# A change to a kernel

A Trainium2 kernel in Tile. Each change is traced through the code before it is run; then its result is given, and at the end why.

## The inputs

From the reference program:

~~~python
D_MODEL = 1024
BATCH = 1
SEQ = 512
DEPTH = 1
CHUNK = 64
GMLP_GROUPS = 8
GMLP_GROUP_DIM = 64
GMLP_WIDTH = GMLP_GROUPS * GMLP_GROUP_DIM
GMLP_BLOCK = 128
DIFF_HEADS = 8
DIFF_QK_DIM = 64
DIFF_V_DIM = 2 * DIFF_QK_DIM
DIFF_QK_WIDTH = DIFF_HEADS * 2 * DIFF_QK_DIM
DIFF_WIDTH = DIFF_HEADS * DIFF_V_DIM
Q_BLOCK = 128
N_GROUPS = 4
EXPERTS_PER_GROUP = 8
N_EXPERTS = N_GROUPS * EXPERTS_PER_GROUP
EXPERT_TOPK = 2
EXPERT_HIDDEN = 512
DISPATCH_BLOCK = 256
ALPHA = (2.0 * DEPTH) ** 0.25
BETA = (8.0 * DEPTH) ** -0.25
LN_EPS = 1e-5
RMS_EPS = 1e-5
OFF_U = 0
OFF_V = OFF_U + GMLP_WIDTH
OFF_Q = OFF_V + GMLP_WIDTH
OFF_K = OFF_Q + DIFF_QK_WIDTH
OFF_VAL = OFF_K + DIFF_QK_WIDTH
OFF_GA = OFF_VAL + DIFF_WIDTH
OFF_GB = OFF_GA + D_MODEL
IN_WIDTH = OFF_GB + D_MODEL
kernel_name = 'hybrid_gmlp_diffattn_hmoe_deepnorm'
~~~

The reference program's inputs, by name, type and shape:

~~~text
x: float32 [1, 512, 1024]
w_in: float32 [1, 1024, 6144]
b_in: float32 [1, 6144]
sg_ln_g: float32 [1, 512]
sg_ln_b: float32 [1, 512]
sg_w: float32 [1, 8, 128, 128]
sg_b: float32 [1, 8, 128]
w_branch_a: float32 [1, 512, 1024]
lam_q1: float32 [1, 64]
lam_k1: float32 [1, 64]
lam_q2: float32 [1, 64]
lam_k2: float32 [1, 64]
subln_g: float32 [1, 128]
w_branch_b: float32 [1, 1024, 1024]
w_out: float32 [1, 1024, 1024]
ln1_g: float32 [1, 1024]
ln1_b: float32 [1, 1024]
w_group: float32 [1, 1024, 4]
b_group: float32 [1, 4]
w_expert: float32 [1, 1024, 32]
b_expert: float32 [1, 32]
w_gate: float32 [1, 32, 1024, 512]
w_up: float32 [1, 32, 1024, 512]
w_down: float32 [1, 32, 512, 1024]
ln2_g: float32 [1, 1024]
ln2_b: float32 [1, 1024]
~~~

## The kernel

This version passes the check below. Parts that the changes do not touch are left out, as marked.

~~~python
import math
from contextlib import ExitStack
import concourse.bass as bass
import concourse.tile as tile
from concourse import mybir
from concourse.bass import ds
from concourse._compat import with_exitstack
F32 = mybir.dt.float32
F32R = mybir.dt.float32r
BF = mybir.dt.bfloat16
F16 = mybir.dt.float16
I32 = mybir.dt.int32
U32 = mybir.dt.uint32
AF = mybir.ActivationFunctionType
OP = mybir.AluOpType
AX = mybir.AxisListType.X
PS = bass.MemoryType.PSUM
T = 512
D = 1024
NT = 4
HEADS = 8
E = 32
FF = 512
CAP = 64
ALPHA = 2.0 ** 0.25
# ... lines 26 to 32 left out
def dram(ap, offset, dims):
    return bass.AP(tensor=ap.tensor, offset=ap.offset + offset, ap=dims)
@with_exitstack
def hybrid_block(ctx: ExitStack, tc: tile.TileContext, x, w_in, b_in, sg_ln_g, sg_ln_b, sg_w, sg_b,
                 w_branch_a, lam_q1, lam_k1, lam_q2, lam_k2, subln_g, w_branch_b, w_out,
                 ln1_g, ln1_b, w_group, b_group, w_expert, b_expert, w_gate, w_up, w_down,
# ... lines 39 to 41 left out
    V, S, G, P = nc.vector, nc.scalar, nc.gpsimd, nc.tensor
# ... lines 43 to 51 left out
    G.affine_select(out=ident, in_=ident, pattern=[[-1, 128]], compare_op=OP.not_equal, fill=1.0,
                    base=0, channel_multiplier=1)
    eps_c = const.tile([128, 1], F32, name="eps_c")
    G.memset(eps_c, EPS)
    def bcast(pool, src, off, n, name, **kw):
        t = pool.tile([128, n], F32, name=name, **kw)
        G.dma_start(t, dram(src, off, [[0, 128], [1, n]]))
# ... lines 59 to 65 left out
    def slot(tag, dtype=F32, shape=(128, 4, 512)):
# ... lines 67 to 86 left out
    def split(src, hi, lo):
        S.copy(hi, src)
        V.tensor_sub(lo, src, hi.bitcast(F32))
# ... lines 90 to 92 left out
    def wload(parts):
        raw = big.tile([128, 2, 512], F32, name="wraw", tag="raw", bufs=2)
        c = 0
        for src, row0, ld, col0, n in parts:
            nc.sync.dma_start(raw[:, :, c:c + n], dram(src, row0 * ld + col0, [[ld, 128], [128 * ld, 2], [1, n]]))
            c += n
        return raw
    def wsplit(raw, nsplit=3):
        w = slot(f"W{wcount[0] % nsplit}", F32R, [128, 2] + list(raw.shape[1:]))
        wcount[0] += 1
        split(raw, w[:, 0], w[:, 1])
# ... lines 104 to 108 left out
    for i in range(2):
        big.tile([128, 2, 512], F32, name="wraw", tag="raw", bufs=2)
# ... lines 111 to 115 left out
    def load_x(d):
        t = O[d // 4][:, d % 4].rearrange("p (t c) -> p t c", t=NT)
        nc.sync.dma_start(t, dram(x, d * 128, [[D, 128], [128 * D, NT], [1, 128]]))
# ... lines 119 to 135 left out
    G.iota(dist, pattern=[[-1, 512]], base=384, channel_multiplier=1, allow_small_or_imprecise_dtypes=True)
# ... lines 137 to 143 left out
    G.dma_start(brow[0:48, :], dram(b_in, 0, [[128, 48], [1, 128]]))
# ... lines 145 to 147 left out
    def bias_columns():
# ... lines 149 to 151 left out
        V.tensor_scalar(sub8, bcol[:, 48:49], 1.0 - LAM_INIT, None, op0=OP.mult)
# ... lines 153 to 155 left out
    for i, src in enumerate((lam_q1, lam_k1, lam_q2, lam_k2)):
        G.dma_start(lq[:, i, :], dram(src, 0, [[0, 128], [1, 64]]))
    def lambda_value():
        lscr, lsum, lexp = lbuf[:, 256:320], lbuf[:, 320:322], lbuf[:, 322:324]
        for i in range(2):
            V.scalar_tensor_tensor(lscr, lq[:, 2 * i], 1.0, lq[:, 2 * i + 1], op0=OP.mult, op1=OP.mult,
                                   accum_out=lsum[:, i:i + 1])
        S.activation(lexp, lsum, AF.Exp)
        V.tensor_scalar(lam, lexp[:, 0:1], lexp[:, 1:2], LAM_INIT, op0=OP.subtract, op1=OP.add)
# ... lines 165 to 172 left out
    def unit_load(i):
# ... lines 174 to 176 left out
        if isinstance(parts, int):
            u, k4 = divmod(parts, 8)
            uraw[i] = big.tile([128, 4, 256], F32, name="wraw", tag="raw", bufs=2)
            nc.sync.dma_start(uraw[i], dram(w_in, k4 * 512 * 6144 + OFF_VAL + u * 256,
# ... lines 181 to 204 left out
    def start_qk(acc, xs):
# ... lines 206 to 218 left out
        cs = [slice(c * 128, (c + 1) * 128) for c in range(4)]
        for kk in range(2):
            for c in range(4):
                for i in range(2):
                    P.matmul(acc[c], lhsT=hi[:, kk, cs[c]], rhs=xT[kk][i], start=kk == 0 and i == 0, stop=False)
# ... lines 224 to 230 left out
            for c in range(4):
                P.matmul(acc[c], lhsT=lo[:, kk, cs[c]], rhs=xT[kk][0], start=False, stop=False)
            step()
    def project_qk(u):
        acc = [bank("acc") for _ in range(4)]
        xs = {}
        for k2 in range(4):
# ... lines 238 to 249 left out
            for c in range(4):
                for kk in range(2):
                    k = 2 * k2 + kk
                    cs = slice(c * 128, (c + 1) * 128)
                    mm3(acc[c], hi[:, kk, cs], lo[:, kk, cs], xT[k][0], xT[k][1], k == 0, k == 7)
# ... lines 255 to 260 left out
    def take_qk(u, c, ps):
# ... lines 262 to 270 left out
        V.scalar_tensor_tensor(lo, ps, b, hi.bitcast(F32), op0=OP.add, op1=OP.subtract)
# ... lines 272 to 277 left out
        for dst, src in moves:
            nc.sync.dma_start(dst.bitcast(F32), src.bitcast(F32))
    def project_v(u):
# ... lines 281 to 283 left out
        raw = [bank("acc") for _ in range(2)]
        for k4 in range(2):
            hi, lo = unit(6 * u + 4 + k4)
            for t in range(NT):
                ts = slice(t * 128, (t + 1) * 128)
                o = raw[t // 2][:, (t % 2) * 256:(t % 2) * 256 + 256]
# ... lines 290 to 295 left out
                if k4 == 1 and t % 2:
                    t2 = t // 2
                    vf = qp.tile([128, 2, 256], F32, name="vf", bufs=1)
                    V.tensor_tensor(vf, raw[t2].rearrange("p (t c) -> p t c", t=2),
                                    bv[:, None, :].to_broadcast([128, 2, 256]), op=OP.add)
# ... lines 301 to 304 left out
    def head_bias(h):
        if h < HEADS:
            biases[h] = ap.tile([128, 512], F32, name="bias", tag="bias")
            G.tensor_scalar(biases[h], dist, -8.0 * 2.0 ** -(h + 1), None, op0=OP.mult)
    o32 = []
    def head_steps(base, h, QS, K1, kl, vh, vl, at_once=False):
# ... lines 311 to 313 left out
        def scores(qt):
# ... lines 315 to 323 left out
            for c in range(2):
                j = qt * 2 + c
                V.tensor_tensor_reduce(ee[qt][c], sp[c][:, :nk], biases[h][:, 512 - nk:], -0.125, 3e38, op0=OP.add,
# ... lines 327 to 332 left out
        def weights(qt):
            j, ra = slice(qt * 2, qt * 2 + 2), small["ra"]
            V.reciprocal(ra[:, j], small["sm"][:, j])
            V.tensor_scalar(ra[:, qt * 2 + 1:qt * 2 + 2], ra[:, qt * 2 + 1:qt * 2 + 2], lam, -1.0, op0=OP.mult, op1=OP.mult)
# ... lines 337 to 339 left out
        def differ(qt):
            ra = small["ra"]
            V.scalar_tensor_tensor(ee[qt][0], ee[qt][0], ra[:, qt * 2:qt * 2 + 1], ee[qt][1], op0=OP.mult, op1=OP.add)
        def transposed(g):
# ... lines 344 to 348 left out
            for i, (qt, kt) in enumerate(blocks):
# ... lines 350 to 354 left out
        def values():
# ... lines 356 to 358 left out
            for kt, g, c0, n in plan:
                for i, (l, r) in enumerate(((vh, 0), (vh, 1), (vl, 0))):
# ... lines 361 to 378 left out
        for i, qt in enumerate((3, 2, 1, 0)):
            plan += [(i + n, f(g, qt)) for n, g in ((4, differ), (3, scale), (2, weights), (1, exps))]
        for i, g in enumerate((2, 1, 0)):
# ... lines 382 to 395 left out
    def sublayer_norm(o32, pm):
# ... lines 397 to 404 left out
        V.scalar_tensor_tensor(hsel, hw[:, 0], 0.0, hw[:, 1], op0=OP.is_equal, op1=OP.add)
# ... lines 406 to 414 left out
        V.scalar_tensor_tensor(rms, rinv[:, 0], low[:, 1:2], rinv[:, 1], op0=OP.mult, op1=OP.add)
        on = []
        for h in range(HEADS):
            pb = bank("w")
            P.matmul(pb, lhsT=hsel[:, h], rhs=rms, start=True, stop=True)
            on.append(gp.tile([128, T], F32, name="on", bufs=2))
            V.scalar_tensor_tensor(on[h], o32[h], sub8, pb, op0=OP.mult, op1=OP.mult)
# ... lines 422 to 438 left out
    def project_uv(part, dst, manual):
# ... lines 440 to 451 left out
        for t in range(NT):
            V.tensor_tensor(dst[:, t], acc[t], buv, op=OP.add)
# ... lines 454 to 497 left out
    def norm_stats(pool, src, nchunk, name):
        st = pool.tile([128, nchunk, 6], F32, name=name + "st", bufs=2)
        for i in range(nchunk):
            V.bn_stats(st[:, i], src[:, i * 512:(i + 1) * 512])
        return norm_finish(pool, st, name)
    def norm_finish(pool, st, name):
        mv = pool.tile([128, 2], F32, name=name + "mv", bufs=2)
        V.bn_aggr(mv, st)
        rstd = pool.tile([128, 1], F32, name=name + "rstd", bufs=2)
        S.activation(rstd, mv[:, 1:2], AF.Sqrt, bias=eps_c)
        V.reciprocal(rstd, rstd)
        return mv[:, 0:1], rstd
    for t in range(NT):
        mean, rstd = norm_stats(gp, vv[:, t], 1, "sg")
        V.scalar_tensor_tensor(vv[:, t], vv[:, t], mean, sgg, op0=OP.subtract, op1=OP.mult)
        V.scalar_tensor_tensor(vv[:, t], vv[:, t], rstd, sgb, op0=OP.mult, op1=OP.add)
        split(vv[:, t], vvh[:, t], vvl[:, t])
    for g in range(8):
        pm = bank("w")
        gs = slice(g * 64, (g + 1) * 64)
        po = pm[:, :256].rearrange("p (n c) -> p n c", n=4)
        mm3(po, wsT[g // 4][0][:, g % 4], wsT[g // 4][1][:, g % 4], vvh[:, :, gs], vvl[:, :, gs], True, True)
        V.scalar_tensor_tensor(vv[:, :, gs], po, bs[:, g:g + 1], uu[:, :, gs], op0=OP.add, op1=OP.mult)
    for f in range(4):
        pt = bank("w")
        for t in range(NT):
            P.transpose(pt[:, t * 128:(t + 1) * 128], vv[:, t, f * 128:(f + 1) * 128], ident)
        split(pt, *zT[f])
    if "zT" in dbg:
        for f in range(4):
            nc.sync.dma_start(dbg["zT"][f], zT[f][0].bitcast(F32))
            nc.sync.dma_start(dbg["zTl"][f], zT[f][1].bitcast(F32))
    gm.close()
    g1.close()
    late2 = mkpool(ctx, "late2", "right")
    hp = mkpool(ctx, "hp", "left")
    h = [hp.tile([128, D], F32, name=f"h{t}") for t in range(NT)]
    sTp = mkpool(ctx, "sTp", "left")
    S_ = [slot(f"S{i}", F32R) for i in range(4)]
    sT = [(S_[f // 2][:, 2 * (f % 2)], S_[f // 2][:, 2 * (f % 2) + 1]) for f in range(8)]
    slot("E1")
    slot("E2")
    mv = mkpool(ctx, "mv", "left")
    p4 = ExitStack()
    rp0 = mkpool(p4, "rp0", "left")
    rq = mkpool(p4, "rq", "left")
    rz = mkpool(p4, "rz", "left")
    p3 = ExitStack()
    rp1 = mkpool(p3, "rp1", "left")
    def big4(i, name, shape=(128, 2, T)):
        return (rp1 if i else rp0).tile(list(shape), F32, name=name, tag=f"t{i}")
    big4(0, "part")
    LA = rq.tile([128, NT, 40], F32, name="LA")
    M8 = rq.tile([128, NT, 2, 8], F32, name="M8")
    wb = rq.tile([128, NT, E], F32, name="wb")
# ... lines 553 to 562 stand in the diff
        order += [(p, c) for p in (NP - 2, NP - 1) for c in range(*cs)]
    where = {pc: i for i, pc in enumerate(order)}
    def chunk_load(dst, i, kk):
        p, c = order[i]
        if c < 8:
            src = dram((w_gate, w_up)[c // 4], (2 * p * D + 256 * (c % 4) + 128 * kk) * FF,
                       [[FF, 128], [D * FF, 2], [1, FF]])
        elif p < NP - 1 or c < 10:
            src = dram(w_down, (2 * p * FF + 256 * (c % 2) + 128 * kk) * D + 512 * ((c - 8) // 2),
                       [[D, 128], [FF * D, 2], [1, 512]])
        else:
            for j in range(2):
                nc.sync.dma_start(dst[:, j].rearrange("p (k c) -> p k c", k=4),
                                  dram(w_down, (2 * p + j) * FF * D + 512 + 256 * (c - 10) + 128 * kk,
                                       [[D, 128], [128 * D, 4], [1, 128]]))
            return
        nc.sync.dma_start(dst, src)
    held = {}
    def halves(tag):
        if tag not in held:
            if tag == "raw":
                held[tag] = [big.tile([128, 2, 512], F32, name="craw", tag="raw", bufs=2) for _ in range(2)]
            elif tag == "F1":
                held[tag] = [slot(tag, F32, (128, 2, 512))]
            else:
                c = slot(tag, F32, (128, 2, 2, 512))
                held[tag] = [c[:, kk] for kk in range(2)]
        return held[tag]
    def load_half(i, kk):
        if (i, kk) not in loaded:
            loaded.add((i, kk))
            if i not in chunks:
                chunks[i] = [None, None]
            if i == 1:
                chunks[i][kk] = halves(("F1", "raw")[kk])[kk]
            else:
                chunks[i][kk] = halves(ring_at(i) if i else "F0")[kk]
            chunk_load(chunks[i][kk], i, kk)
    def load_chunks(i0, i1):
        for i in range(i0, min(i1, 12 * (E // 2))):
            for kk in range(2):
                load_half(i, kk)
    def chunk(p, r, j, k):
        return chunks[where[p, r + k // 2]][k % 2][:, j]
    front = [(w_in, k2 * 256, 6144, OFF_GB, 512) for k2 in range(3, 4)]
    for n in range(2):
        if n:
            front += [(w_in, k2 * 256, 6144, OFF_GB + 512, 512) for k2 in range(4)]
        front += [(w_branch_b, k2 * 256, 1024, n * 512, 512) for k2 in range(4)]
        front += [(w_branch_a, k2 * 256, 1024, n * 512, 512) for k2 in range(2)]
        front += [(w_in, k2 * 256, 6144, OFF_GA + n * 512, 512) for k2 in range(4)]
    w_out0 = len(front)
    front += [(w_out, (v % 4) * 256, 1024, (v // 4) * 512, 512) for v in range(8)]
    raws, units = {}, {}
    def front_load(i):
        if i < len(front):
            raws[i] = wload([front[i]])
            c = i - w_out0 + 10
            if 5 <= c < 15:
                load_chunks(c, c + 1)
    def front_split(i):
        if i < len(front):
            v = i - w_out0
# ... lines 626 to 632 stand in the diff
        front_load(i + 4)
        return units[i]
    desc = const.tile([128, 32], F32, name="desc")
    G.iota(desc, pattern=[[-1, 32]], base=32, channel_multiplier=0, allow_small_or_imprecise_dtypes=True)
    eid = const.tile([128, E], F32, name="eid")
    G.iota(eid, pattern=[[1, E]], base=0, channel_multiplier=0, allow_small_or_imprecise_dtypes=True)
    grp = const.tile([128, E], F32, name="grp")
    G.iota(grp.rearrange("p (g e) -> p g e", g=4), pattern=[[1, 4], [0, 8]], base=0, channel_multiplier=0,
           allow_small_or_imprecise_dtypes=True)
    io1 = const.tile([128, CAP], F32, name="io1")
    G.iota(io1, pattern=[[1, CAP]], base=1, channel_multiplier=0, allow_small_or_imprecise_dtypes=True)
    ones_b = const.tile([128, 128], BF, name="ones_b")
    G.memset(ones_b, 1.0)
    tri = const.tile([128, 128], BF, name="tri")
    G.affine_select(out=tri, in_=ones_b, pattern=[[1, 128]], compare_op=OP.is_gt, fill=0.0, base=0,
                    channel_multiplier=-1)
    sel = const.tile([128, NT, E], BF, name="sel")
    identb = const.tile([128, 128], F16, name="identb")
    V.tensor_copy(identb, ident)
    aux = const.tile([128, NT, E // 2, 8], F16, name="aux")
    for t in range(NT):
        G.memset(aux[:, t, :, 1], float(128 * t))
    G.iota(aux[:, :, :, 0], pattern=[[0, NT], [0, E // 2]], base=1, channel_multiplier=1,
           allow_small_or_imprecise_dtypes=True)
    wr = rz.tile([128, 8, 72], F32, name="wr")
    G.memset(wr, 0.0)
    nc.sync.dma_start(wr[:, :, 32:36], dram(w_group, 0, [[4, 128], [512, 8], [1, 4]]))
    nc.sync.dma_start(wr[:, :, 0:32], dram(w_expert, 0, [[32, 128], [128 * 32, 8], [1, 32]]))
    tmp = big4(2, "tmp")[:, 0]
    gbr, ones_f, br = tmp[0:16, 0:128], tmp[:, 128:256], tmp[:, 256:292]
    G.dma_start(gbr[0:8], dram(ln1_g, 0, [[128, 8], [1, 128]]))
    G.dma_start(gbr[8:16], dram(ln1_b, 0, [[128, 8], [1, 128]]))
    G.dma_start(br[:, 32:36], dram(b_group, 0, [[0, 128], [1, 4]]))
    G.dma_start(br[:, 0:32], dram(b_expert, 0, [[0, 128], [1, 32]]))
    G.memset(ones_f, 1.0)
    rc_ = rq.tile([128, 36], F32, name="rc")
    gbc = const.tile([128, 3, 8], F32, name="gbc")
    def fold_router():
# ... lines 671 to 673 left out
        V.tensor_scalar(gbc[:, 1], gbc[:, 0], 1.0 / HSCALE, None, op0=OP.mult)
        V.tensor_copy(gbc[:, 2], pgb[:, 8:16])
        V.tensor_tensor(wr[:, :, 36:72], wr[:, :, 0:36], gbc[:, 2, :, None].to_broadcast([128, 8, 36]), op=OP.mult)
        V.tensor_tensor(wr[:, :, 0:36], wr[:, :, 0:36], gbc[:, 0, :, None].to_broadcast([128, 8, 36]), op=OP.mult)
    def router_sums():
# ... lines 679 to 683 left out
        V.scalar_tensor_tensor(wc, psc[:, None, 0:36].to_broadcast([128, 8, 36]), -1.0 / D, wc, op0=OP.mult, op1=OP.add)
    def fm_product(us, rhs, tag, done=None, between={}):
        acc = [bank(tag) for _ in range(4)]
        for k2, u in enumerate(us):
            hi, lo = u if isinstance(u, tuple) else front_unit(u)
            for c in range(4):
                cs = slice(c * 128, (c + 1) * 128)
                for kk in range(2):
                    k = 2 * k2 + kk
                    mm3(acc[c], hi[:, kk, cs], lo[:, kk, cs], rhs[k][0], rhs[k][1], k == 0, k == len(rhs) - 1)
# ... lines 694 to 702 left out
        at = 11 * n
# ... lines 704 to 706 left out
            V.tensor_mul(pc[c], pc[c], ps)
        fm_product(range(at, at + 4) if n else gate_units + [units[0]], xT, "acc", gate_b)
        at += 4 if n else 1
        yield
        fm_product(range(at, at + 4), oT, "w", branch_b)
        prod = fm_product(range(at + 4, at + 6), zT, "acc", None, between)
        sgt = big4(2, "sg")
        def gate_a(c, ps):
            sg = sgt[:, c % 2]
            S.activation(sg, ps, AF.Sigmoid, bias=bcol[:, 32 + 4 * n + c:33 + 4 * n + c])
            V.tensor_mul(sg, sg, prod[c])
            hi, lo = sT[4 * n + c]
            G.tensor_add(pc[c], pc[c], sg)
            later(2, lambda: S.copy(hi, pc[c]))
            later(3, lambda: V.tensor_sub(lo, pc[c], hi.bitcast(F32)))
        fm_product(range(at + 6, at + 10), xT, "w", gate_a)
    front_load(0)
    front_split(0)
    front_load(1)
    front_load(2)
    first = branches(0, {(0, 1): fold_router, (1, 1): router_sums})
    next(first)
    front_split(1)
    front_load(3)
    front_split(2)
    front_load(4)
    with tc.manual_schedule():
        for _ in first:
            pass
        load_chunks(2, 5)
        for t in range(NT):
            nc.sync.dma_start(h[t], x[0, t * 128:(t + 1) * 128, :])
        for _ in branches(1, {}):
            pass
    p3.close()
# ... lines 742 to 754 stand in the diff
        ts = slice(t * 128, (t + 1) * 128)
        for kk in range(2):
            k = 2 * (v % 4) + kk
            mm3(acc[t], sT[k][0][:, ts], sT[k][1][:, ts], hi[:, kk], lo[:, kk], k == 0, k == 7)
    def residual(acc, n, t):
        hn = h[t][:, n * 512:(n + 1) * 512]
        V.scalar_tensor_tensor(hn, hn, ALPHA, acc[t], op0=OP.mult, op1=OP.add)
    def stats(n, t):
        V.bn_stats(st1[t][:, n], h[t][:, n * 512:(n + 1) * 512])
    def transposes(n, t):
        pt = bank("acc")
        for i in range(4):
            P.transpose(pt[:, i * 128:(i + 1) * 128], h[t][:, n * 512 + i * 128:n * 512 + (i + 1) * 128], ident)
        if n:
            hT = rx.tile([128, 4, 128], F32, name="hT1")
        else:
            if t % 2 == 0:
                hTs[t // 2] = big4(0, "hT", (128, 2, 4, 128))
            hT = hTs[t // 2][:, t % 2]
        S.copy(hT, pt.rearrange("p (a b) -> p a b", a=4))
        return hT
    def logits_mm(n, t):
        pl = bank("acc")
        if n:
            P.matmul(pl[:, :36], lhsT=ident, rhs=LA[:, t, :36], start=True, stop=False)
        for d in range(4):
            P.matmul(pl[:, :36], lhsT=(hT1 if n else hT0)[t][:, d], rhs=wr[:, 4 * n + d, 0:36], start=not n and d == 0,
                     stop=d == 3)
        return pl
    def logits0(t):
        V.tensor_copy(LA[:, t, :36], logits_mm(0, t)[:, :36])
    def choose(t, pl, rstd):
        L, m8, o1 = LA[:, t], M8[:, t], O1[:, t]
        V.scalar_tensor_tensor(L[:, :36], pl[:, :36], rstd, rc_, op0=OP.mult, op1=OP.add)
        if "L" in dbg:
# ... lines 790 to 792 left out
        V.max(out=m8[:, 0], in_=L[:, 32:40])
        V.max_index(out=i8[:, 0], in_max=m8[:, 0], in_values=L[:, 32:40])
        V.tensor_scalar(M, grp, i8[:, 0, 0:1], -BIG, op0=OP.not_equal, op1=OP.mult)
        V.tensor_add(M, M, L[:, 0:32])
        V.max(out=m8[:, 1], in_=M)
        V.max_index(out=i8[:, 1], in_max=m8[:, 1], in_values=M)
        V.tensor_scalar(o1, eid, i8[:, 1, 0:1], None, op0=OP.is_equal)
        V.scalar_tensor_tensor(sel[:, t], eid, i8[:, 1, 1:2], o1, op0=OP.is_equal, op1=OP.add)
# ... lines 801 to 806 left out
    def rank(t, pr):
        V.scalar_tensor_tensor(RS[:, t], pr[:, :E], 1.0, sel[:, t], op0=OP.add, op1=OP.mult)
        V.tensor_tensor(oh0[:, t].rearrange("p (e s) -> p e s", e=2), io1[:, None, :].to_broadcast([128, 2, CAP]),
                        RS[:, t, 0:2, None].to_broadcast([128, 2, CAP]), op=OP.is_equal)
    def evacuate(pg, first=False):
        shape = (128, 8, 128)
        xe = big4(0, "xe", shape) if first else mv.tile(list(shape), F32, name="xe", tag="xh")
        for d in (3,4,0,5,1,6,2,7) if first else range(8):
            src = pg[d // 4][:, (d % 4) * 128:(d % 4 + 1) * 128]
            g, b = gbc[:, 0 if first else 1, d:d + 1], gbc[:, 2, d:d + 1]
            if d < 4:
                S.activation(xe[:, d], src, AF.Identity, bias=b, scale=g)
            else:
                V.tensor_scalar(xe[:, d], src, g, b, op0=OP.mult, op1=OP.add)
# ... lines 821 to 831 left out
    def gate_weights():
        gs, w1, w2 = [gw[:, i] for i in range(3)]
        V.tensor_reduce(gs, gx[:, :, 0:4], axis=AX, op=OP.add)
        ex = gx[:, :, 4]
        V.scalar_tensor_tensor(w1, ex, 1.0, gs, op0=OP.add, op1=OP.mult)
# ... lines 837 to 845 left out
        V.tensor_scalar(ax[:, :, :, 0], wv, WSCALE, None, op0=OP.mult)
        V.scalar_tensor_tensor(rv, wv, WSCALE, ax[:, :, :, 0], op0=OP.mult, op1=OP.subtract)
        V.tensor_copy(ax[:, :, :, 1], rv)
        V.tensor_sub(ax[:, :, :, 2], rv, ax[:, :, :, 1])
    mvs, rstds = {}, {}
    def aggregate1(t):
        mvs[t] = rq.tile([128, 2], F32, name="l1mv", bufs=2)
        V.bn_aggr(mvs[t], st1[t])
        rstds[t] = rq.tile([128, 1], F32, name="l1rstd", bufs=2)
        S.activation(rstds[t], mvs[t][:, 1:2], AF.Sqrt, bias=eps_c)
    def inverse1(t):
        V.reciprocal(rstds[t], rstds[t])
    def norm1(t):
        nb = rq.tile([128, 1], F32, name="l1nb", bufs=2)
        V.tensor_scalar(nb, mvs[t][:, 0:1], rstds[t], -1.0, op0=OP.mult, op1=OP.mult)
        S.activation(h[t], h[t], AF.Identity, bias=nb, scale=rstds[t])
    with tc.manual_schedule():
        S.activation(warm, eps_c, AF.Sqrt)
        load_chunks(0, 1)
        load_half(1, 0)
        acc0 = [bank("acc") for _ in range(NT)]
        for v in range(4):
            front_unit(w_out0 + v)
            for t in range(NT):
                out_proj(acc0, v, t)
                step()
        acc1 = [bank("w") for _ in range(NT)]
        front_split(w_out0 + 6)
        for t in range(NT):
            out_proj(acc1, 4, t)
            residual(acc0, 0, t)
            stats(0, t)
        front_split(w_out0 + 7)
        for t in range(NT):
            out_proj(acc1, 5, t)
            hT0[t] = transposes(0, t)
            if t:
# ... lines 883 to 889 stand in the diff
            rank(t, rank_mm(t))
        for t in range(NT):
            out_proj(acc1, 6, t)
            if t:
                hT1[t - 1] = transposes(1, t - 1)
                norm1(t - 1)
            else:
                logits0(NT - 1)
            out_proj(acc1, 7, t)
            if t:
                pl[t - 1] = logits_mm(1, t - 1)
            residual(acc1, 1, t)
            stats(1, t)
            aggregate1(t)
            if t == 2:
                oh0 = rx.tile([128, NT, CAP * 2], F32, name="oh0")
            if t >= 2:
                rank_of(t - 2)
            if t:
                choose(t - 1, pl[t - 1], rstds[t - 1])
            inverse1(t)
        load_chunks(18, 22)
        t = NT - 1
        pg = [bank("w"), bank("w")]
        hT1[t] = transposes(1, t)
        norm1(t)
        gather0_mm(pg, 0)
        pl[t] = logits_mm(1, t)
        rank_of(t - 1)
        choose(t, pl[t], rstds[t])
        gather0_mm(pg, 1)
        gather0_mm(pg, 2, range(4))
        rank_of(t)
        gather0_mm(pg, 2, range(4, 8))
        gather0_mm(pg, 3)
        xe = evacuate(pg, True)
        gate_exps()
    def gate_up(p, xe, filler=None):
        pg, pu = bank("acc"), bank("acc")
        for o, base in ((pg, 0), (pu, 4)):
            ks = range(8) if p or base else (3,4,5,0,1,6,2,7)
            for k in ks:
                if filler and base and k % 2:
                    filler(k // 2)
                for j in range(2):
                    P.matmul(o[j * 64:(j + 1) * 64, :], lhsT=xe[:, k, j * 64:(j + 1) * 64],
                             rhs=chunk(p, base, j, k), start=k == ks[0], stop=k == ks[-1],
                             skip_group_check=True)
        if p:
            done = where[p, 7] + 1
            load_chunks(done - 8 + AHEAD, done + AHEAD)
        return pg, pu
# ... lines 942 to 948 stand in the diff
    slot("E4")
    mw = mkpool(ctx, "mw", "left")
    HS = [late3.tile([128, 4, D], F16, name=f"hs{i}", tag=f"E{3 + i}") for i in range(2)]
    hs = {}
    y = h
    for tag in ("ohi", "olo"):
        mw.tile([128, 512], F32, name=tag, tag=tag)
    for i in range(2):
        mw.tile([128, NT, 2, CAP], F16, name="oh", tag="oh", bufs=2)
    def split_h(t):
# ... lines 959 to 968 stand in the diff
                        RS[:, :, 2 * p:2 * p + 2, None].to_broadcast([128, NT, 2, CAP]), op=OP.is_equal)
        return oh.rearrange("p t e s -> p t (e s)")
    def gather_mm(pg, ohf, d0, d1):
        for d in range(d0, d1):
            for t in range(NT):
                for j in range(2):
                    P.matmul(pg[d // 4][:, (d % 4) * 128:(d % 4 + 1) * 128], lhsT=hs[t][j][:, d * 128:(d + 1) * 128],
                             rhs=ohf[:, t], start=d % 4 == 0 and t == 0 and j == 0, stop=t == NT - 1 and j == 1,
                             skip_group_check=True)
    def slot_info(p, ohf, tag="w"):
        pi = bank(tag)
        for t in range(NT):
            P.matmul(pi[:, :8], lhsT=ohf[:, t], rhs=aux[:, t, p], start=t == 0, stop=t == NT - 1)
        tid = mw.tile([128, 1], F32, name="tid", bufs=2)
        ws = mw.tile([128, 1], F32, name="ws", bufs=2)
        V.tensor_reduce(tid, pi[:, 0:2], axis=AX, op=OP.add)
        V.tensor_reduce(ws[0:64], pi[0:64, 2:5], axis=AX, op=OP.add)
        V.tensor_reduce(ws[64:128], pi[64:128, 5:8], axis=AX, op=OP.add)
        return tid, ws
    def token_hot(tid):
        ohT = mv.tile([128, T], F32R, name="ohT", tag="ohT")
        V.tensor_scalar(ohT, tok1, tid, None, op0=OP.is_equal)
        return ohT
    def glu(pg, pu, scale=1.0 / WSCALE):
        sl = mw.tile([128, FF], F32, name="sl", tag="olo")
        S.activation(sl, pg, AF.Silu)
        V.scalar_tensor_tensor(sl, sl, scale, pu, op0=OP.mult, op1=OP.mult)
        return sl
    def glu_transpose(sl, tag="w", hT=None):
        pt = bank(tag)
        for f in range(4):
            P.transpose(pt[:, f * 128:(f + 1) * 128], sl[:, f * 128:(f + 1) * 128], ident)
        if hT is None:
            hT = mv.tile([128, 4, 128], F32, name="hT", tag="xh")
        S.copy(hT, pt.rearrange("p (a b) -> p a b", a=4))
        return hT
# ... lines 1005 to 1013 left out
    def down(p, n, hT, ws):
# ... lines 1015 to 1018 left out
        V.scalar_tensor_tensor(ol, po, ws, oh.bitcast(F32), op0=OP.mult, op1=OP.subtract)
        return oh, ol
    def combine(p, n, ohT, oh, ol):
        pcs = [bank("w") for _ in range(NT)]
        for i, o in enumerate((oh, ol)):
            for t in range(NT):
                P.matmul(pcs[t], lhsT=ohT[:, t * 128:(t + 1) * 128], rhs=o, start=i == 0, stop=i == 1)
# ... lines 1026 to 1028 left out
    def overflow():
        mx = nc.values_load(cnti[0:1, E:E + 1], min_val=0, max_val=T)
        with tc.If(mx > CAP):
            wov = O1
            V.scalar_tensor_tensor(wov, RS, float(CAP), Wm, op0=OP.is_gt, op1=OP.mult)
            ecur = mw.tile([128, 1], F32, name="ecur")
            V.memset(ecur, float(E + 1))
            with tc.For_i(0, E, 1) as e:
                V.tensor_scalar(ecur, ecur, -1.0, None, op0=OP.add)
                ce = nc.values_load(cnti[0:1, ds(e, 1)], min_val=0, max_val=T)
                with tc.If(ce > CAP):
                    for t in range(NT):
                        wc = mw.tile([128, 1], F32, name="wc")
                        scr = mw.tile([128, E], F32, name="oscr")
                        V.scalar_tensor_tensor(scr, desc, ecur, wov[:, t], op0=OP.is_equal, op1=OP.mult, accum_out=wc)
                        pgu = [bank("acc"), bank("acc")]
                        for d2 in range(2):
# ... lines 1046 to 1052 left out
                            for i in range(4):
                                d = 4 * d2 + i
                                V.tensor_scalar(hx[:, i], pt[:, i * 128:(i + 1) * 128], gbc[:, 1, d:d + 1],
                                                gbc[:, 2, d:d + 1], op0=OP.mult, op1=OP.add)
                            for i in range(4):
                                k = 4 * d2 + i
                                for src, o in ((w_gate, pgu[0]), (w_up, pgu[1])):
                                    for c in range(2):
                                        cs = slice(c * 256, (c + 1) * 256)
                                        w = mw.tile([128, 1, 256], F32, name="ow")
                                        G.dma_start(w, src[0][ds(e, 1), k * 128:(k + 1) * 128, cs]
                                                    .rearrange("o p f -> p o f"))
                                        P.matmul(o[:, cs], lhsT=hx[:, i], rhs=w[:, 0],
                                                 start=k == 0 and c == 0, stop=k == 7, skip_group_check=True)
                        aT = glu_transpose(glu(*pgu, 1.0), hT=mv.tile([128, 4, 128], F32, name="aT", tag="ohT"))
                        for n in range(2):
                            po = bank("acc")
                            for k in range(4):
                                for c in range(2):
                                    cs = slice(n * 512 + c * 256, n * 512 + (c + 1) * 256)
                                    w = mw.tile([128, 1, 256], F32, name="ow")
                                    G.dma_start(w, w_down[0][ds(e, 1), k * 128:(k + 1) * 128, cs]
                                                      .rearrange("o p f -> p o f"))
                                    P.matmul(po[:, c * 256:(c + 1) * 256], lhsT=aT[:, k], rhs=w[:, 0],
                                             start=k == 0 and c == 0, stop=k == 3, skip_group_check=True)
                            yn = y[t][:, n * 512:(n + 1) * 512]
                            V.scalar_tensor_tensor(yn, po, wc, yn, op0=OP.mult, op1=OP.add)
    st2 = [mw.tile([128, 3, 6], F32, name=f"st2{t}") for t in range(NT)]
    ones_r = mw.tile([1, 128], F32R, name="ones_r")
    zero_b = mw.tile([128, 128], BF, name="zero_b")
    cnti = const.tile([1, E + 1], I32, name="cnti")
    def counts():
        pn = bank("w")
        for t in range(NT):
            P.matmul(pn[:32, :E], lhsT=ones_b[:, :32], rhs=sel[:, t], start=t == 0, stop=t == NT - 1)
        V.tensor_copy(cnti[:, :E], pn[0:1, :E])
        V.tensor_reduce(cnti[:, E:E + 1], pn[0:1, :E], axis=AX, op=OP.max)
    warm2 = mw.tile([128, 1], F32, name="warm2")
    def ln2_params():
        l2 = halves(ring_at(12 * NP))
        for i, src in enumerate((ln2_g, ln2_b)):
            G.dma_start(l2[i][0:1], dram(src, 0, [[0, 1], [512, 2], [1, 512]]))
        return l2
    def row_parts(row, hi, lo):
        split(row, hi, lo)
        return hi, lo
    def spread(parts, pb, **kw):
        for i in range(2):
            P.matmul(pb, lhsT=ones_r, rhs=parts[i], start=i == 0, stop=i == 1 and not kw, **kw)
    pc = []
    def y_banks():
        pc.extend(bank("w") for _ in range(NT))
        return lambda t: P.matmul(pc[t], lhsT=ident, rhs=y[t][:, 512:], start=True, stop=False, skip_group_check=True)
    def pair(p, gu, ohf, nxt):
        tid, ws = slot_info(p, ohf)
        sl = glu(*gu)
# ... lines 1109 to 1126 stand in the diff
        nx2 = one_hot(p + 2) if p + 2 < NP else None
        if p != OVERFLOW_AFTER:
            gu = gate_up(p + 1, xe, y_banks() if p == NP - 3 else None)
        return gu, nxt, nx2, xe
    def last_pairs(gu, ohf, nxt):
        G.memset(ones_r.bitcast(F32), 1.0)
        G.memset(zero_b, 0.0)
        pp = (NP - 2, NP - 1)
        l2 = ln2_params()
        spare = [ring_at(12 * NP + i) for i in range(1, 5)]
        for tag in spare:
            held.pop(tag, None)
        ov = {}
        for n in range(2):
            v = slot(spare[n], F32R)
            ov[pp[0], n], ov[pp[1], n] = (v[:, 0], v[:, 1]), (v[:, 2], v[:, 3])
        hot = slot(spare[2], F32R)
        hTs = slot(spare[3])
        parts = {}
        for j in range(4):
            places = (ov[pp[j // 2], 0][j % 2], ov[pp[j // 2], 1][j % 2]) if j < 3 else (hot[:, 2], hot[:, 3])
            parts[j] = row_parts(l2[j // 2][0:1, j % 2], *[v[0:1] for v in places])
        ohT, ws, hT = {}, {}, {}
        def expand(p, gu, ohf, filler=()):
            tid, ws[p] = slot_info(p, ohf, "acc")
            sl = glu(*gu)
            for f in filler[:1]:
                f()
            i = p - pp[0]
            hT[p] = glu_transpose(sl, "acc", hTs[:, i].rearrange("p (a b) -> p a b", a=4))
            for f in filler[1:]:
                f()
            ohT[p] = hot[:, i]
            V.tensor_scalar(ohT[p], tok1, tid, None, op0=OP.is_equal)
        def split_out(p, n, po, cs):
            oh, ol = [v[:, cs] for v in ov[p, n]]
            S.activation(oh, po[:, cs], AF.Copy, scale=ws[p])
            V.scalar_tensor_tensor(ol, po[:, cs], ws[p], oh.bitcast(F32), op0=OP.mult, op1=OP.subtract)
# ... lines 1165 to 1180 left out
        def combine0(p, ts):
            for t in ts:
                p0 = bank("acc")
                for h in range(2):
                    P.matmul(p0, lhsT=ohT[p][:, t * 128:(t + 1) * 128], rhs=ov[p, 0][h], start=h == 0, stop=h == 1)
                V.tensor_add(y[t][:, 0:512], y[t][:, 0:512], p0)
        def combine1(p, cs, hs=range(2), stop=False):
            for h in hs:
                for t in range(NT):
                    P.matmul(pc[t][:, cs], lhsT=ohT[p][:, t * 128:(t + 1) * 128], rhs=ov[p, 1][h][:, cs],
                             start=False, stop=stop and h == 1, skip_group_check=True)
        def columns(po, m):
            p = pp[1]
            cs = slice(m * 128, (m + 1) * 128)
            for k in range(4):
                for j in range(2):
                    P.matmul(po[j * 64:(j + 1) * 64, cs], lhsT=hT[p][:, k, j * 64:(j + 1) * 64],
# ... lines 1198 to 1227 left out
    def finish(l2, shift, combine_rest):
# ... lines 1229 to 1238 left out
        def scaled(t):
            V.scalar_tensor_tensor(z[:, t], pc[t], mv2[:, t, 0:1], l2[0][:, 1], op0=OP.subtract, op1=OP.mult)
        def inverse(t):
            V.reciprocal(sc[:, t, 0:1], sc[:, t, 0:1])
        def offset(t):
            V.tensor_scalar(sc[:, t, 1:2], mv2[:, t, 0:1], sc[:, t, 0:1], -1.0, op0=OP.mult, op1=OP.mult)
        def diagonal(t):
            S.activation(diag[:, t], ident, AF.Copy, scale=sc[:, t, 0:1])
            P.matmul(pz[t], lhsT=diag[:, t], rhs=z[:, t], start=False, stop=True, skip_group_check=True)
        def store(t, n):
            cs = slice(n * 512, (n + 1) * 512)
            nc.sync.dma_start(out[0, t * 128:(t + 1) * 128, cs], y[t][:, cs])
        def first_pool(t):
            yn = y[t][:, 0:512]
            S.activation(yn, yn, AF.Identity, bias=sc[:, t, 1:2], scale=sc[:, t, 0:1])
            G.tensor_mul(yn, yn, l2[0][:, 0])
            G.tensor_add(yn, yn, l2[1][:, 0])
        def first_dve(t):
            yn = y[t][:, 0:512]
            V.scalar_tensor_tensor(yn, yn, mv2[:, t, 0:1], l2[0][:, 0], op0=OP.subtract, op1=OP.mult)
            V.scalar_tensor_tensor(yn, yn, sc[:, t, 0:1], l2[1][:, 0], op0=OP.mult, op1=OP.add)
        def second(t):
            S.copy(y[t][:, 512:], pz[t])
        def second_dve(t):
            V.scalar_tensor_tensor(y[t][:, 512:], z[:, t], sc[:, t, 0:1], pz[t], op0=OP.mult, op1=OP.add)
        def keep_warm(n):
            for i in range(n):
                P.matmul(pz[3], lhsT=zero_b, rhs=ones_b[:, None, :].to_broadcast([128, 4, 128]), start=False, stop=False,
                         skip_group_check=True)
        ops = dict(k=keep_warm, s=last_stats, q=root, z=scaled, r=inverse, o=offset, d=diagonal, p=first_pool, v=first_dve, c=second,
                   w=second_dve, x=lambda t: store(t, 1), y=lambda t: store(t, 0))
        for t in range(2):
            spread(shift, pz[t], skip_group_check=True)
        combine_rest()
        for t in range(2, NT):
            spread(shift, pz[t], skip_group_check=True)
# ... lines 1275 to 1291 stand in the diff
            gu, ohf, nxt, xe = pair(p, gu, ohf, nxt)
    if "RS" in dbg:
        nc.sync.dma_start(dbg["RS"], RS)
        nc.sync.dma_start(dbg["Wm"], Wm)
    overflow()
    with tc.manual_schedule():
        gu = gate_up(OVERFLOW_AFTER + 1, xe)
        for p in range(OVERFLOW_AFTER + 1, NP - 2):
            gu, ohf, nxt, xe = pair(p, gu, ohf, nxt)
        finish(*last_pairs(gu, ohf, nxt))
_INS = ['x', 'w_in', 'b_in', 'sg_ln_g', 'sg_ln_b', 'sg_w', 'sg_b', 'w_branch_a', 'lam_q1', 'lam_k1', 'lam_q2',
        'lam_k2', 'subln_g', 'w_branch_b', 'w_out', 'ln1_g', 'ln1_b', 'w_group', 'b_group', 'w_expert', 'b_expert',
        'w_gate', 'w_up', 'w_down', 'ln2_g', 'ln2_b']
_OUTS = [((1, 512, 1024), 'float32')]
def kernel(**inputs):
    import numpy as _np
    import concourse.bacc as _bacc
    from concourse.bass_utils import run_bass_kernel_spmd as _run
    nc = _bacc.Bacc("TRN2", target_bir_lowering=False, num_devices=1, dynamic_dma_scratch_size=SCRATCH)
    arrays, args = {}, []
    for name in _INS:
        a = _np.ascontiguousarray(inputs[name])
        arrays[f"in_{name}_dram"] = a
        args.append(nc.dram_tensor(f"in_{name}_dram", a.shape, mybir.dt.from_np(a.dtype), kind="ExternalInput").ap())
    for i, (shape, dtype) in enumerate(_OUTS):
        dt = mybir.dt.from_np(_np.dtype(dtype))
        args.append(nc.dram_tensor(f"out_{i}_dram", shape, dt, kind="ExternalOutput").ap())
    with tile.TileContext(nc) as tc:
        hybrid_block(tc, *args)
    r = _run(nc, [arrays], core_ids=[0])
    got = tuple(r.results[0][f"out_{i}_dram"] for i in range(len(_OUTS)))
    return got[0]
~~~

## The check

Each version is built for the chip and then run in the instruction-level simulator with its race detector on. The run must end, and the outputs must be finite and agree with the reference within bounds. A version can fail by a data race, a semaphore race, a deadlock, NaN or inf, wrong values, a read of memory that it has not written, or a refusal by the build. The simulator fills memory that was never written with NaN and refuses most reads of bytes that still belong to an earlier tile. Tile gives a tile its slot at its first write; tiles of one tag take their slots in the order in which the code first writes them, while other ready work may be reordered; a deadlock over slots is found when the kernel is built.

## Change 1, to the kernel above

~~~diff
--- before.py
+++ after.py
@@ -553,10 +553,13 @@
     gx = rq.tile([128, NT, 8], F32, name="gx")
     gw = rq.tile([128, 3, NT], F32, name="gw")
     G.memset(LA, -BIG)
+    AHEAD = 21
     ring = ["E0", "E1", "E2", "O0", "O1", "O2", "O3", "Z0", "Z1", "X0", "X1", "X2", "X3", "S0", "S1"]
     chunks, loaded = {}, set()
     def ring_at(i):
-        return ring[(i - 2) % len(ring)]
+        if i < 22:
+            return ring[i - 2]
+        return (ring[:10] + ["raw"] + ring[10:])[(i - 22) % AHEAD]
     NP = E // 2
     order = [(p, c) for p in range(NP - 2) for c in range(12)]
     for cs in ((0, 8), (8, 10), (10, 12)):
@@ -626,7 +629,7 @@
             if v >= 5:
                 ring.append(f"W{wcount[0] % 3}")
             if v == 7:
-                ring[-2:] = ["S2", ring[-2], "S3", ring[-1], "raw"]
+                ring[-2:] = ["S2", ring[-2], "S3", ring[-1]]
             units[i] = wsplit(raws.pop(i))
     def front_unit(i):
         front_split(i + 2)
@@ -742,13 +745,11 @@
     rx = mkpool(p4, "rx", "left")
     st1 = [rq.tile([128, 2, 6], F32, name=f"st1{t}") for t in range(NT)]
     warm = const.tile([128, 1], F32, name="warm")
-    lgb1 = mv.tile([128, 2, 512], F32, name="lgb1", tag="xh")
-    lg = [mv.tile([128, 512], F32, name="lg0", tag="ohT"), lgb1[:, 0]]
-    lb = [mv.tile([128, 512], F32, name="lb0", tag="tok1"), lgb1[:, 1]]
-    for n in range(2):
-        for v, src in ((lg[n], ln1_g), (lb[n], ln1_b)):
-            G.dma_start(v, dram(src, n * 512, [[0, 128], [1, 512]]))
-            G.tensor_scalar(v, v, ALPHA, None, op0=OP.mult)
+    lgb = {}
+    def load_lgb(n):
+        lgb[n] = halves("raw")[n]
+        for i, src in enumerate((ln1_g, ln1_b)):
+            G.dma_start(lgb[n][:, i], dram(src, n * 512, [[0, 128], [1, 512]]))
     hT0, hT1, hTs = {}, {}, {}
     def out_proj(acc, v, t):
         hi, lo = units[w_out0 + v]
@@ -883,7 +884,7 @@
                 logits0(t - 1)
         load_chunks(15, 17)
         load_half(1, 1)
-        load_half(22, 0)
+        load_lgb(0)
         load_chunks(17, 18)
         pl = {}
         def rank_of(t):
@@ -942,7 +943,7 @@
     with tc.manual_schedule():
         gu = gate_up(0, xe)
         gate_weights()
-    AHEAD = len(ring)
+    assert len(ring) + 1 == AHEAD
     p4.close()
     late3 = mkpool(ctx, "late3", "right")
     slot("E3")
@@ -959,10 +960,11 @@
         hs[t] = [HS[t // 2][:, 2 * (t % 2) + j] for j in range(2)]
         S.activation(hs[t][0], h[t], AF.Copy, scale=HSCALE)
         V.scalar_tensor_tensor(hs[t][1], h[t], HSCALE, hs[t][0], op0=OP.mult, op1=OP.subtract)
+    load_lgb(1)
     def scale_h(eng, t, n):
         cs = slice(n * 512, (n + 1) * 512)
-        eng.tensor_mul(y[t][:, cs], h[t][:, cs], lg[n])
-        eng.tensor_add(y[t][:, cs], y[t][:, cs], lb[n])
+        eng.scalar_tensor_tensor(y[t][:, cs], h[t][:, cs], ALPHA, lgb[n][:, 0], op0=OP.mult, op1=OP.mult)
+        eng.scalar_tensor_tensor(y[t][:, cs], lgb[n][:, 1], ALPHA, y[t][:, cs], op0=OP.mult, op1=OP.add)
     def one_hot(p):
         oh = mw.tile([128, NT, 2, CAP], F16, name="oh", tag="oh", bufs=2)
         V.tensor_tensor(oh, io1[:, None, None, :].to_broadcast([128, NT, 2, CAP]),
@@ -1109,18 +1111,22 @@
         pg = [bank("acc"), bank("acc")]
         gather_mm(pg, nxt, 0, 2)
         hT = glu_transpose(sl)
+        ohT = token_hot(tid)
         if p == 0:
-            for t in range(1, NT):
+            for t in range(NT):
                 scale_h(V, t, 0)
-        ohT = token_hot(tid)
         gather_mm(pg, nxt, 2, 4)
         o0 = down(p, 0, hT, ws)
         gather_mm(pg, nxt, 4, 6)
         combine(p, 0, ohT, *o0)
         o1 = down(p, 1, hT, ws)
-        load_chunks(12 * p + 8 + AHEAD, 12 * (p + 1) + AHEAD)
+        load_chunks(12 * p + 7 + AHEAD, 12 * (p + 1) + AHEAD - (p == 0))
         gather_mm(pg, nxt, 6, 8)
         xe = evacuate(pg)
+        if p == 0:
+            for t in range(NT):
+                scale_h(V, t, 1)
+            load_chunks(11 + AHEAD, 12 + AHEAD)
         combine(p, 1, ohT, *o1)
         if p == 0:
             counts()
@@ -1275,17 +1281,11 @@
         for op in 'k7 s0 q0 s1 q1 z0 r0 d0 o0 p0 z1 r1 d1 o1 c0 x0 k5 s2 q2 s3 q3 p1 c1 x1 y0 z2 r2 d2 z3 r3 d3 v2 y2 c2 x2 v3 y3 y1 c3 x3'.split():
             ops[op[0]](int(op[1:]))
     with tc.manual_schedule():
-        load_chunks(0, AHEAD + 8)
+        load_chunks(0, AHEAD + 7)
         ohf = one_hot(0)
         for t in range(NT):
             split_h(t)
         nxt = one_hot(1)
-        for t in range(3):
-            scale_h(G, t, 1)
-        for t in range(3, NT):
-            scale_h(V, t, 1)
-        for t in range(1):
-            scale_h(V, t, 0)
         tok1 = mv.tile([128, T], F32, name="tok1", tag="tok1")
         G.iota(tok1, pattern=[[1, T]], base=1, channel_multiplier=0, allow_small_or_imprecise_dtypes=True)
         for p in range(OVERFLOW_AFTER + 1):
~~~

### Trace

1. Hunks in diff order.
   - a: `AHEAD = 21` moves up. `ring_at` uses the bare list below index 22 and a 21-entry list with `"raw"` at position 10 above it.
   - b: the list built at `v == 7` loses its `"raw"` entry.
   - c: the `mv` tiles `lgb1`, `lg0`, `lb0` (tags xh, ohT, tok1) and their GpSimd scaling go. `load_lgb(n)` writes `halves("raw")[n]`.
   - d: `load_half(22, 0)` becomes `load_lgb(0)`.
   - e: an assert replaces `AHEAD = len(ring)`.
   - f: `load_lgb(1)` is added, and `scale_h` becomes two `scalar_tensor_tensor` calls.
   - g: in `pair`, `token_hot` moves up, `scale_h` runs for all t and both n at p == 0, and the load ranges change.
   - h: the preload ends at `AHEAD + 7`, and the early `scale_h` calls go.

2. Ring length. The list starts with 15 entries. At v = 5, 6, 7 one W tag each is appended, giving 18. Then `ring[-2:] = ["S2", ring[-2], "S3", ring[-1]]` leaves 16 + 4 = 20. The assert reads 20 + 1 == 21 and holds. The upper list has 10 + 1 + 10 = 21 entries, matching `% AHEAD`.

3. Can `ring[i - 2]` go past the end while the list is short? `load_chunks(2, 5)` touches positions 0 to 2. `front_load` reaches chunk 14, position 12, of at least 15 entries. Chunks 15 to 21 are loaded after `front_split(w_out0 + 7)` and use positions 13 to 19: S0, S1, W, S2, W, S3, W. These are the same tags as before. Chunks 0 and 1 take F0, F1 and raw, with no call of `ring_at` for chunk 1. This closes.

4. Does each reload overwrite a chunk already read? Chunk 22 has index 0, E0, which held chunk 2. Chunk 27 has index 5, O2, which held chunk 7. `load_chunks(0, AHEAD + 7)` stops at 27, so it replaces only chunks 2 to 7, all read by `gate_up(0, xe)` earlier in the code. Chunk 28 has index 6, O3, which held chunk 8, a `w_down` chunk of pair 0. It is now loaded in the pair, not in the preload, and that is why the bound dropped by one.

5. Pair 0: `load_chunks(12 * p + 7 + AHEAD, 12 * (p + 1) + AHEAD - (p == 0))` is (28, 32). Chunks 28 to 31 go to O3, Z0, Z1, X0, the places of chunks 8 to 11. Both `down` calls stand before it, so their reads are already recorded. Then `load_chunks(11 + AHEAD, 12 + AHEAD)` is (32, 33), index 10, raw.

6. Pair 1: `gate_up(1, xe)` has done = 20 and loads (33, 41). Chunk 33 is index 11, X1, the place of chunk 12. Chunk 40 is index 18, `ring[17]`, the place of chunk 19. These were just read. `pair(1)` loads (40, 45): 40 is already in `loaded`, 41 and 42 take the places of 20 and 21, and 43 and 44 wrap to E0 and E1, the places of 22 and 23. Those are pair 1's down chunks. From here the distance is 21 everywhere. Middle trip: chunk 116 has index 94 % 21 = 10, raw, after chunk 95. Nothing is overwritten before its reads.

7. Tail. `ring_at(192)` has index 170 % 21 = 2, E2, last holding chunk 171 (149 % 21 = 2). Spares 193 to 196 give O0, O1, O2, O3, which held 172 to 175. The former list gave E1, E2, O0, O1, O2, which held those same chunk numbers. So tail tags shift but the chunks displaced do not. `slot(spare[n], F32R)` uses 8 KiB per partition, like the `(128, 2, 2, 512)` chunk form. Raw holds chunk 179 in the last round, in halves of `[128, 2, 512]`, and `dst[:, j].rearrange(...)` suits either form. Lines 1165 to 1180 and 1198 to 1227 are left out; they work on chunk numbers through names that keep their meaning as far as the printed code shows.

8. Who writes `lgb[0]`? `load_half(1, 1)` calls `halves("raw")`, makes both `craw` tiles and first writes `craw[1]`. `load_lgb(0)` next writes `craw[0]`, both planes, on 128 partitions and 512 columns each. The former code also wrote `craw[1]` first and `craw[0]` second. Both raw slots become free when the splits of the last `wraw` tiles end, and `front_split(w_out0 + 7)` stands before. The issuer is now GpSimd; its wait is on S and V splits issued earlier, which wait for nothing later on GpSimd. No cycle.

9. Is `craw[1]` overwritten too soon? Chunk 1 half 1 is read by `gate_up(0, xe)` at k = 3. `load_lgb(1)` is traced after that block, on the same tile object, so Tile orders the DMA after those matmuls even when it moves other work. `lgb[1]` is not read before `scale_h(V, t, 1)` in pair 0. Correctly ordered.

10. Is `lgb` overwritten before its last read? Chunk 32 is the first load to raw after it. `load_chunks(28, 32)` excludes 32, the preload ends at 27, and `gate_up(1)` starts at 33. The only load of 32 follows both scale loops in code order. The sync queue waits for V there, but chunks 12 to 19 that `gate_up(1)` needs were loaded already, so PE and V can proceed. This closes the riskiest reuse.

11. Values. Formerly h·(ALPHA·g) + ALPHA·b. Now `(h * ALPHA) * lgb[n][:, 0]`, then `(lgb[n][:, 1] * ALPHA) + y`. These are equal up to rounding. `lgb[n][:, 0]` is `ln1_g` and `[:, 1]` is `ln1_b`, with offset `n * 512`. The instructions are on VectorE with fp32 SBUF operands on all 128 partitions and an immediate scalar; all start in the same quadrant, so the hang rule for two inputs in different quadrants that the Trainium skill gives on its VectorE page does not apply. The same-engine read after write of y is ordered by Tile's own waits.

12. Order against other users of h. `split_h` reads every `h[t]` before pair 0; gathers then use `hs`. n = 0 scaling for all four t precedes `combine(p, 0, ...)`, and n = 1 scaling precedes `combine(p, 1, ...)`. The former scaling of t = 0 at n = 0 and of all t at n = 1 is thus moved, not lost: 4 + 4 halves in all, each once, since `p == 0` occurs once.

13. `mv` tags. xh still needs 4 KiB for `xe`, and ohT and tok1 2 KiB each, so the maxima do not change. tok1's `G.iota` formerly waited for `lb0` to be released; now it has no earlier occupant. `token_hot` before `scale_h` reads `tok1` and takes tag ohT, now with no `lg0` before it. `hT` (xh) is last read by `down(p, 1, ...)`, ahead of `xe = evacuate(pg)`. `mkpool` is left out; the former code also first called `mv.tile` after later pools were opened, so late tags in mv were already in use there.

14. PSUM pressure: the added V work sits between `evacuate` and `combine(p, 1)`, and holds no bank that V itself waits for. `combine` takes its w banks afterwards. No slot cycle appears.

15. Weighing: no fault was found. The riskiest new access is chunk 32's DMA into the raw tiles holding `lgb`, closed by `load_chunks(11 + AHEAD, 12 + AHEAD)` standing after both scale loops, with 32 excluded from the range before. What remains is the unseen pool code and tail lines. The forecast is a pass.

Verdict before the run: it passes the check (chance of passing: 88 in 100).

### Result

The version passed the check. It also gave the right result on a Trainium2 chip.

## Why change 1 passed

A near version deadlocked:

~~~text
DeadlockException: Deadlock detected!
Tile tok1_4385 (needed by I-4386, InstIota from kernel.py::1287) is waiting for a slot of tag 'tok1' (without tag= or offset=, a tile's tag is its name) of pool 'mv' (bufs=1); all of that tag's slots are held by lb0_3744.
Tile hT_4423 (needed by I-4424, InstTensorCopy from kernel.py::1003) is waiting for a slot of tag 'xh' of pool 'mv' (bufs=1); all of that tag's slots are held by lgb1_3742.
If the tiles on a line above must be live at the same time, raise bufs= for their tag or give some of them another tag.
  line 1316, in kernel: with tile.TileContext(nc) as tc:
~~~

From that version to this one (the hunks that bear on the fault; 4 others are left out):

~~~diff
--- before.py
+++ after.py
@@ -554,8 +554,11 @@
     gw = rq.tile([128, 3, NT], F32, name="gw")
     G.memset(LA, -BIG)
+    AHEAD = 21
     ring = ["E0", "E1", "E2", "O0", "O1", "O2", "O3", "Z0", "Z1", "X0", "X1", "X2", "X3", "S0", "S1"]
     chunks, loaded = {}, set()
     def ring_at(i):
-        return ring[(i - 2) % len(ring)]
+        if i < 22:
+            return ring[i - 2]
+        return (ring[:10] + ["raw"] + ring[10:])[(i - 22) % AHEAD]
     NP = E // 2
     order = [(p, c) for p in range(NP - 2) for c in range(12)]
@@ -743,11 +746,9 @@
     st1 = [rq.tile([128, 2, 6], F32, name=f"st1{t}") for t in range(NT)]
     warm = const.tile([128, 1], F32, name="warm")
-    lgb1 = mv.tile([128, 2, 512], F32, name="lgb1", tag="xh")
-    lg = [mv.tile([128, 512], F32, name="lg0", tag="ohT"), lgb1[:, 0]]
-    lb = [mv.tile([128, 512], F32, name="lb0", tag="tok1"), lgb1[:, 1]]
-    for n in range(2):
-        for v, src in ((lg[n], ln1_g), (lb[n], ln1_b)):
-            G.dma_start(v, dram(src, n * 512, [[0, 128], [1, 512]]))
-            G.tensor_scalar(v, v, ALPHA, None, op0=OP.mult)
+    lgb = {}
+    def load_lgb(n):
+        lgb[n] = halves("raw")[n]
+        for i, src in enumerate((ln1_g, ln1_b)):
+            G.dma_start(lgb[n][:, i], dram(src, n * 512, [[0, 128], [1, 512]]))
     hT0, hT1, hTs = {}, {}, {}
     def out_proj(acc, v, t):
@@ -960,8 +961,9 @@
         S.activation(hs[t][0], h[t], AF.Copy, scale=HSCALE)
         V.scalar_tensor_tensor(hs[t][1], h[t], HSCALE, hs[t][0], op0=OP.mult, op1=OP.subtract)
+    load_lgb(1)
     def scale_h(eng, t, n):
         cs = slice(n * 512, (n + 1) * 512)
-        eng.tensor_mul(y[t][:, cs], h[t][:, cs], lg[n])
-        eng.tensor_add(y[t][:, cs], y[t][:, cs], lb[n])
+        eng.scalar_tensor_tensor(y[t][:, cs], h[t][:, cs], ALPHA, lgb[n][:, 0], op0=OP.mult, op1=OP.mult)
+        eng.scalar_tensor_tensor(y[t][:, cs], lgb[n][:, 1], ALPHA, y[t][:, cs], op0=OP.mult, op1=OP.add)
     def one_hot(p):
         oh = mw.tile([128, NT, 2, CAP], F16, name="oh", tag="oh", bufs=2)
@@ -1119,5 +1121,5 @@
         combine(p, 0, ohT, *o0)
         o1 = down(p, 1, hT, ws)
-        load_chunks(12 * p + 8 + AHEAD, 12 * (p + 1) + AHEAD)
+        load_chunks(12 * p + 7 + AHEAD, 12 * (p + 1) + AHEAD - (p == 0))
         gather_mm(pg, nxt, 6, 8)
         xe = evacuate(pg)
@@ -1125,4 +1127,5 @@
             for t in range(NT):
                 scale_h(V, t, 1)
+            load_chunks(11 + AHEAD, 12 + AHEAD)
         combine(p, 1, ohT, *o1)
         if p == 0:
~~~

The place that could most easily have broken is who still holds the single slots of `mv`. The near version kept `lb0` under tag `tok1` and `lgb1` under `xh` (`bufs=1`), while `scale_h` already ran inside pair 0.

There `token_hot` reads `tok1` before the n = 0 `scale_h` calls, the last readers of `lb0`. `hT` takes `xh` and feeds both `down` calls before the n = 1 calls, the last readers of `lgb1`. In manual order on VectorE each slot therefore waits for work queued behind its own user. The message names both pairs: `tok1_4385` held by `lb0_3744`, and `hT_4423` held by `lgb1_3742`.

The rule comes from the message: a tile waits until its tag's slot is released. The original kernel was protected by order: every n = 1 call ran before pair 0, and the remaining n = 0 calls stood before `token_hot`.

The new version moves the parameters to `lgb[n] = halves("raw")[n]`, so `tok1`, `ohT` and `xh` have no such holder. The next user of raw, chunk 32, is kept safe by `12 * (p + 1) + AHEAD - (p == 0)` and by `load_chunks(11 + AHEAD, 12 + AHEAD)` after both scale loops. Loading it earlier is not run.

The trace in hindsight. The forecast was right. Step 13 decided it: `tok1` "has no earlier occupant" and `ohT` "now with no `lg0` before it". It did not spell out the matching `lgb1` to `hT` cycle on `xh`. Step 10 closed the risk the move creates, with chunk 32 last.

Step 14 is false: "the added V work sits between `evacuate` and `combine(p, 1)`". Only the four n = 1 halves sit there; the t = 0 half of n = 0 was added earlier, before `gather_mm(pg, nxt, 2, 4)`. The conclusion stands.

The ring counts recount correctly: 20 + 1 entries, chunk 32 at index 10, chunk 192 at index 2. Step 7's tail and step 13's pool placement rested partly on left-out lines; the pass settles both for this version.

To carry over. When reads of a parameter tile are moved later in a manually scheduled Tile kernel, check for each single-slot tag whether the next tile of that tag feeds an instruction queued ahead of the old tile's last reader. When the parameters move to another buffer, check that its next load stands after those reads.
